# A change to a kernel

A Trainium2 kernel in Tile for eight cores. Each change is traced through the code before it is run; then its result is given, and at the end why.

## The inputs

From the reference program:

~~~python
D_MODEL = 1024
BATCH = 1
SEQ = 256
DEPTH = 1
CHUNK = 64
Q_BLOCK = 128
EPS = 1e-6
N_HEADS = 16
N_KV_HEADS = 4
HEAD_DIM = 64
ROPE_DIM = HEAD_DIM // 4
ROPE_THETA = 500000.0
IDX_HEADS = 8
IDX_DIM = 64
TOPK_MAX = 256
SSD_D_INNER = 2 * D_MODEL
SSD_HEAD_DIM = 64
SSD_HEADS = SSD_D_INNER // SSD_HEAD_DIM
SSD_GROUPS = 4
SSD_STATE = 128
SSD_CONV = 4
SSD_XBC = SSD_D_INNER + 2 * SSD_GROUPS * SSD_STATE
N_EXPERT_GROUPS = 4
EXPERTS_PER_GROUP = 8
EXPERT_TOPK = 2
EXPERT_HIDDEN = 256
Q_W = N_HEADS * HEAD_DIM
KV_W = N_KV_HEADS * HEAD_DIM
IQ_W = IDX_HEADS * IDX_DIM
SPLITS = (Q_W, KV_W, KV_W, IQ_W, IDX_DIM, IDX_HEADS, SSD_D_INNER, SSD_XBC, SSD_HEADS, D_MODEL, D_MODEL)
IN_PROJ_W = sum(SPLITS)
kernel_name = "hybrid_dsa_ssd_hiermoe_block"
~~~

The reference program's inputs, by name, type and shape, before any split over the cores:

~~~text
x: bfloat16 [1, 256, 1024]
attn_norm: bfloat16 [1, 1024]
w_in: bfloat16 [1, 1024, 9320]
q_norm: bfloat16 [1, 64]
k_norm: bfloat16 [1, 64]
idx_k_norm: bfloat16 [1, 64]
conv_w: bfloat16 [1, 4, 3072]
conv_b: bfloat16 [1, 3072]
dt_bias: bfloat16 [1, 32]
a_log: bfloat16 [1, 32]
d_skip: bfloat16 [1, 32]
ssd_norm: bfloat16 [1, 2048]
w_attn_branch: bfloat16 [1, 1024, 1024]
w_ssd_branch: bfloat16 [1, 2048, 1024]
w_out: bfloat16 [1, 1024, 1024]
ffn_norm: bfloat16 [1, 1024]
w_route_group: bfloat16 [1, 1024, 4]
b_route_group: bfloat16 [1, 4]
w_route_expert: bfloat16 [1, 1024, 32]
b_route_expert: bfloat16 [1, 32]
w_gate: bfloat16 [1, 4, 8, 1024, 256]
w_up: bfloat16 [1, 4, 8, 1024, 256]
w_down: bfloat16 [1, 4, 8, 256, 1024]
~~~

## The kernel

This version passes the check below. Parts that the changes do not touch are left out, as marked.

~~~python
import numpy as np
import concourse.bass as bass
from concourse import mybir
from concourse.kernels.custom_comms import mesh
F32 = mybir.dt.float32
BF = mybir.dt.bfloat16
ACT = mybir.ActivationFunctionType
ALU = mybir.AluOpType
AX = mybir.AxisListType
G = [list(range(8))]
C8 = ("core_a", "core_b", "hbm")
NEG = -1.0e30
EPS = 1e-6
CAP = 80
def input_shard_spec():
    return {
        "w_attn_branch": (None, C8, None),
        "w_ssd_branch": (None, C8, None),
        "w_gate": (None, ("core_a", "core_b"), "hbm", None, None),
        "w_up": (None, ("core_a", "core_b"), "hbm", None, None),
        "w_down": (None, ("core_a", "core_b"), "hbm", None, None),
    }
def _tables():
    half = 8
    inv = np.float32(500000.0) ** (-np.arange(half, dtype=np.float32) * np.float32(2.0) / np.float32(16))
    ang = np.arange(256, dtype=np.float32)[:, None] * inv[None, :].astype(np.float32)
    c, s = np.cos(ang.astype(np.float64)), np.sin(ang.astype(np.float64))
# ... lines 28 to 63 left out
    cs4 = np.stack([np.tile(cos_[:, own], (1, 1, 4)) for cos_ in (cos2, sin2)], 2)
# ... lines 65 to 71 left out
    return tab, adm8, cs4.reshape(128, 4096).astype(np.float32), tabb, pair.astype(np.float32), np.tile(np.arange(1, 257), (128, 1))
def kernel(tc, ins, outs):
    nc = tc.nc
    V, S, P, T, Q = nc.vector, nc.scalar, nc.gpsimd, nc.tensor, nc.sync
# ... lines 76 to 89 left out
    with tc.sbuf_pool(name="sb", bufs=1) as sb, tc.sbuf_pool(name="sp_", bufs=12) as sp_, tc.sbuf_pool(name="lp_", bufs=4) as lp_, tc.psum_pool(name="pp", bufs=8) as pp:
        def st(name, shape, dt=F32, tag=None):
            return sb.tile(shape, dt, name=name, tag=tag or name)
        def tm(name, shape, dt=F32):
            n = int(np.prod(shape[1:])) * (4 if dt == F32 else 2)
            assert n <= 2048
            return (lp_ if n > 1024 else sp_).tile(shape, dt, name=name, tag="x")
        def ps(name, dt=F32):
            return pp.tile([128, 512 if dt == F32 else 1024], dt, name=name, tag="b")
# ... lines 99 to 105 left out
        S.dma_start(out=gAb[:], in_=ins["attn_norm"][0].rearrange("(k p) -> p k", p=128))
        S.dma_start(out=tabb[:, 0:128], in_=tabb_d[:, 0:128])
        wi = ins["w_in"][0].rearrange("(k p) n -> p k n", p=128)
        def wload(name, off, n, tag=None):
            w = st(name, [128, 8, n], BF, tag=tag)
            Q.dma_start(out=w[:], in_=wi[:, :, bass.ds(off, n)])
            return w
        gB1 = st("gB1", [128, 3, 64], BF)
        S.dma_start(out=gB1[:, 0, :], in_=ins["idx_k_norm"][:, :].to_broadcast([128, 64]))
# ... lines 115 to 171 left out
        wgu = st("wgu", [128, 4, 2, 8, 256], BF)
        wg = [wgu[:, e, 0] for e in range(4)]
        wu = [wgu[:, e, 1] for e in range(4)]
        def loads0():
            V.memset(wgu[:, :, :, 0, 0:1], 0.0)
            V.memset(wdA[:, 0:2, 0, 0:1], 0.0)
            Q.dma_start(out=rb[:, 0:4], in_=ins["b_route_group"][:, :].to_broadcast([32, 4]))
            Q.dma_start(out=rb[:, 4:36], in_=ins["b_route_expert"][:, :].to_broadcast([32, 32]))
            Q.dma_start(out=wrb[:, :, 0:4], in_=ins["w_route_group"][0].rearrange("(k p) n -> p k n", p=128))
            Q.dma_start(out=wrb[:, :, 4:36], in_=ins["w_route_expert"][0].rearrange("(k p) n -> p k n", p=128))
            for e in range(4):
                for w, nm in ((wg[e], "w_gate"), (wu[e], "w_up")):
                    Q.dma_start(out=w, in_=ins[nm][0, 0, e].rearrange("(k p) n -> p k n", p=128))
            load_d(0)
            load_d(1)
        def load_d(e):
            Q.dma_start(out=wd[e], in_=ins["w_down"][0, 0, e].rearrange("(k p) n -> p k n", p=128))
        def loads1():
            P.memset(wdA[:, 2:4, 0, 0:1], 0.0)
            load_d(2)
            load_d(3)
        def last_trigger():
            return next(i for i in reversed(nc.cur_bb.bb.instructions) if "RemoteDMABroadcast" in type(i).__name__)
        o = 0
        def tb(n):
            nonlocal o
            a = tab[:, o:o + n]; o += n
            return a
        ident, perm, c16, s16, u0, sel, mske, msko = [tb(n) for n in (128, 128, 32, 32, 256, 32, 8, 8)]
        tri = u0[:, 0:128]
        identb, neg2 = tabb[:, 0:128], tabb[:, 128:384]
        sel3 = tabb[0:96, 384:896]
        slt = tabb[:, 896:960]
# ... lines 205 to 212 left out
        def rpow(o_, i_, shape_ap):
            P.tensor_tensor(o_, i_, shape_ap, ALU.pow)
        ET = mybir.EngineType
        def projT(name, lhs):
            p_ = ps(name)
            for k in range(8):
                for hl in range(2):
                    T.matmul(p_[:, 0:256], lhsT=lhs(k), rhs=xhl[:, k, hl, :], start=(k == 0 and hl == 0), stop=(k == 7 and hl == 1))
            return p_
        def projN(p_, t, n, w):
            for k in range(8):
                for hl in range(2):
                    T.matmul(p_[:, 0:n], lhsT=xhl[:, k, hl, t * 128:(t + 1) * 128], rhs=w(k), start=(k == 0 and hl == 0), stop=(k == 7 and hl == 1))
# ... lines 226 to 233 left out
        RS = st("RS", [128, 256])
        cc = c16.rearrange("p (t d) -> p t d", t=2)
        sn = s16.rearrange("p (t d) -> p t d", t=2)
        with tc.manual_schedule(engines={ET.PE, ET.Activation, ET.DVE}):
            V.tensor_copy(gA[:], gAb[:])
            for k2 in range(4):
                tp = ps("tp", BF)
                for kk in range(2):
                    for t in range(2):
                        k = 2 * k2 + kk
                        T.transpose(tp[:, kk * 256 + t * 128:kk * 256 + (t + 1) * 128], xt[:, t, k * 128:(k + 1) * 128], identb)
                for kk in range(2):
                    k = 2 * k2 + kk
                    S.activation(xhl[:, k, 0, :], tp[:, kk * 256:(kk + 1) * 256], ACT.Copy, scale=gA[:, k:k + 1])
                for kk in range(2):
                    k = 2 * k2 + kk
# ... lines 250 to 257 left out
            for t in range(2):
                S.activation(junk[:], xt[:, t, :], ACT.Square, accum_out=ss[:, t:t + 1])
                S.activation(A1[:, t, :], pi[t][:, 0:76], ACT.Copy)
            V.tensor_scalar(ms[:], ss[:], 1.0 / 1024, EPS, op0=ALU.mult, op1=ALU.add)
            V.tensor_scalar(es[:], ms[:], EPS, None, op0=ALU.mult)
# ... lines 263 to 280 left out
            S.activation(hs1[:], hs1[:], ACT.Exp, scale=-0.5)
            S.activation(iqs[:], iqp[:, 0:128], ACT.Copy)
            gBi = st("gBi", [128, 64])
            V.tensor_copy(gBi[:], gB1[:, 0, :])
# ... lines 285 to 304 left out
            V.tensor_tensor(iqT[:], iqt1[:], iqt2[:], ALU.add)
            S.activation(RS[:], rsp[:, 0:256], ACT.Copy)
            pB = projT("xp", lambda k: w_B[:, k, :])
            ikT = st("ikT", [128, 256])
            tq = ps("tq")
            for t in range(2):
                for b in range(2):
                    T.matmul(tq[b * 64:(b + 1) * 64, t * 128:(t + 1) * 128], lhsT=A1[:, t, 0:64], rhs=ident, start=True, stop=True)
            S.activation(ikT[:], tq[:, 0:256], ACT.Copy)
            vp2 = ps("vp2", BF)
            for i in range(4):
                T.transpose(vp2[:, 16 * i:16 * i + 5], rw[:, i * 128:(i + 1) * 128], identb[0:5, 0:5])
            vvc = st("vvc", [128, 4, 5])
            iws = st("iws", [128, 2])
# ... lines 319 to 334 left out
            def cv0(i, p_):
                if p_ is None:
                    V.tensor_tensor(xc[:, i, 3:259], xc[:, i, 3:259], RS[:], ALU.mult)
                else:
                    V.tensor_tensor(xc[:, i, 3:259], p_[:, 0:256], RS[:], ALU.mult)
                acc[i] = tm(f"acc{i}", [128, 256])
                S.activation(acc[i][:], xc[:, i, 0:256], ACT.Identity, scale=vvc[:, i, 0:1], bias=vvc[:, i, 4:5])
            def cvj(i, j):
                V.scalar_tensor_tensor(acc[i][:], xc[:, i, j:j + 256], vvc[:, i, j:j + 1], acc[i][:], op0=ALU.mult, op1=ALU.add)
            def cvt(i):
                th = tm(f"th{i}", [128, 256])
                S.activation(th[:], acc[i][:], ACT.Tanh, scale=0.5)
                return th
            def cvs(i, th):
                V.scalar_tensor_tensor(sc[:, i, :], th[:], 1.0, acc[i][:], op0=ALU.add, op1=ALU.mult)
# ... lines 350 to 366 left out
            pC = ps("xp")
            def cproj(ks):
                for k in ks:
                    for hl in range(2):
                        T.matmul(pC[:, 0:256], lhsT=w_C[:, k, :], rhs=xhl[:, k, hl, :], start=(k == 0 and hl == 0), stop=(k == 7 and hl == 1))
# ... lines 372 to 384 left out
            def rnd(n=1):
                for _ in range(n):
                    V.max(m8[:], wk[:])
                    V.match_replace(wk[:], m8[:], wk[:], -3.0e38)
# ... lines 389 to 414 left out
            A = st("A", [128, 2, 3, 64], tag="A")
            VP = st("VP", [128, 2, 2, 128])
            P.memset(VP[:], 0.0)
            for t in range(2):
                S.activation(A[:, t].rearrange("p h d -> p (h d)"), pq[t][:, 0:192], ACT.Copy)
            sq = tm("sq", [128, 2, 3, 64])
            P.tensor_tensor(sq[:], A[:], A[:], ALU.mult)
            for t in range(2):
                for hh in range(2):
                    S.activation(VP[:, t, hh, hh * 64:hh * 64 + 64], pq[t][:, 192:256], ACT.Copy, scale=rstd[:, t:t + 1])
            S.activation(ar[:], att[0:4, 0:256], ACT.Copy)
            V.max(m8[:], wk[:])
            cvj(3, 1)
# ... lines 428 to 438 left out
            for i in range(2):
                S.activation(xc[:, i, 3:259], px[i][:, 0:256], ACT.Copy)
            V.max(m8[:], wk[:])
            cvs(3, th3)
# ... lines 443 to 445 left out
            MB = st("MB", [128, 2, 256], BF)
# ... lines 447 to 476 left out
        with tc.manual_schedule(engines={ET.PE}):
            vp3 = ps("vp3", BF)
            T.transpose(vp3[:, 0:10], vec[:], identb[0:10, 0:10])
            vv = st("vv", [128, 10])
            V.tensor_copy(vv[:], vp3[:, 0:10])
# ... lines 482 to 484 left out
            for k in range(8):
                T.transpose(op_[:, k * 32:(k + 1) * 32], xo[:, k * 128:(k + 1) * 128], identb[0:32, 0:32])
            S.activation(xoT[:].rearrange("p k q -> p (k q)"), op_[:, 0:256], ACT.Copy)
            zs = st("zs", [128, 2, 256], tag="junk")
            for i in range(2):
# ... lines 490 to 503 left out
            V.tensor_copy(hT[:, 0:2, :].rearrange("p h n -> p (h n)"), tq2[0:64, :])
            S.activation(hT[:, 2, :], tk2[0:64, 0:256], ACT.Copy)
            yap = ps("yap")
            nm_ = st("nm_", [128, 2, 2]); sm_ = st("sm_", [128, 2, 2]); rc_ = st("rc_", [128, 2, 2])
            lps, pes = [], []
            for t in range(2):
                n = 128 * (t + 1)
                lp = ps("lp")
                T.matmul(lp[:, 0:2 * n], lhsT=identb, rhs=MB[:, t, 0:n].unsqueeze(1).to_broadcast([128, 2, n]), start=True, stop=False)
                for h in range(2):
                    T.matmul(lp[:, h * n:(h + 1) * n], lhsT=hT[:, h, t * 128:(t + 1) * 128], rhs=hT[:, 2, 0:n], start=False, stop=h == 1)
                lps.append(lp)
            for t in range(2):
                n = 128 * (t + 1)
                lv = lps[t][:, 0:2 * n].rearrange("p (h n) -> p h n", h=2)
                V.reduce_max(nm_[:, t, :], lv, axis=AX.X)
                V.tensor_scalar(nm_[:, t, :], nm_[:, t, :], -1.0, None, op0=ALU.mult)
                pe = tm(f"pe{t}", [128, 2, n])
                for h in range(2):
                    S.activation(pe[:, h, :], lv[:, h, :], ACT.Exp, bias=nm_[:, t, h:h + 1], accum_out=sm_[:, t, h:h + 1])
                V.reciprocal(rc_[:, t, :], sm_[:, t, :])
                for h in range(2):
                    V.tensor_scalar(pe[:, h, :], pe[:, h, :], rc_[:, t, h:h + 1], None, op0=ALU.mult)
                pes.append(pe)
            Gs = st("Gs", [128, 384])
            gp = ps("gp")
            T.matmul(gp[:, 0:256], lhsT=sc[:, 2, 0:128], rhs=sc[:, 3, :], start=True, stop=True)
            gp2 = ps("gp2")
            T.matmul(gp2[:, 0:128], lhsT=sc[:, 2, 128:256], rhs=sc[:, 3, 128:256], start=True, stop=True)
            S.activation(Gs[:, 0:256], gp[:, 0:256], ACT.Copy, scale=0.25)
            S.activation(Gs[:, 256:384], gp2[:, 0:128], ACT.Copy, scale=0.25)
            Xd = st("Xd", [128, 2, 256], tag="xo")
            for t in range(2):
                xtp = ps("xtp")
                for i in range(2):
                    T.transpose(xtp[:, i * 128:(i + 1) * 128], sc[:, i, t * 128:(t + 1) * 128], ident)
                V.tensor_tensor(Xd[:, t, :].rearrange("p (h d) -> p h d", h=4), xtp[:, 0:256].rearrange("p (h d) -> p h d", h=4), dth[:, t, :].unsqueeze(2).to_broadcast([128, 4, 64]), ALU.mult)
            Dc = st("Dc", [128, 2])
            V.tensor_scalar(Dc[0:64, :], hvf[0:64, 2, 0::2], 0.5, None, op0=ALU.mult)
            V.tensor_scalar(Dc[64:128, :], hvf[64:128, 2, 1::2], 0.5, None, op0=ALU.mult)
            dec4 = st("dec4", [128, 4, 384], tag="xo4")
            for h in range(4):
                bp = ps("bp")
                T.matmul(bp[:, 0:256], lhsT=sel3[:, h * 128:(h + 1) * 128], rhs=a3[:], start=True, stop=False)
                T.matmul(bp[:, 256:384], lhsT=sel3[:, h * 128:(h + 1) * 128], rhs=a3[:, 128:256], start=False, stop=False)
                T.matmul(bp[:, 0:128], lhsT=identb, rhs=neg2[:, 0:128], start=False, stop=False)
                T.matmul(bp[:, 256:384], lhsT=identb, rhs=neg2[:, 0:128], start=False, stop=True)
                S.activation(dec4[:, h, 0:256], bp[:, 0:256], ACT.Exp, bias=nac[:, 0, h:h + 1])
                S.activation(dec4[:, h, 256:384], bp[:, 256:384], ACT.Exp, bias=nac[:, 1, h:h + 1])
            gsx = st("gsx", [128, 2, 8, 32])
            GT = st("GT", [128, 2, 8, 32])
            def gate(a):
                gz = tm(f"gz{a}", [128, 256])
                V.tensor_tensor(gz[:], gpp[:, 0:256], RS[:], ALU.mult)
                S.activation(gsx[:, a].rearrange("p s (t q) -> p t s q", t=2), gz[:].rearrange("p (t s q) -> p t s q", t=2, s=8), ACT.Tanh, scale=0.5)
                mesh.tile_mesh_alltoall_device(tc, GT[:, a], gsx[:, a], "R p S f -> S p R f", replica_groups=G, stream=f"g{a}")
            gpp = ps("gpp")
            pTs = []
            for h in range(2):
                for k in range(4 * h, 4 * h + 4):
                    for hl in range(2):
                        T.matmul(gpp[:, 0:256], lhsT=w_g[:, k, 0, :], rhs=xhl[:, k, hl, :], start=(k == 0 and hl == 0), stop=(k == 7 and hl == 1))
                pt = ps("pt")
                T.transpose(pt[:, 0:128], pes[0][:, h, :], ident)
                T.transpose(pt[:, 128:256], pes[1][:, h, 0:128], ident)
                T.transpose(pt[:, 256:384], pes[1][:, h, 128:256], ident)
                pT = tm(f"pT{h}", [128, 384])
                if h:
                    S.activation(pT[:], pt[:, 0:384], ACT.Copy)
                else:
                    V.tensor_copy(pT[:], pt[:, 0:384])
                pTs.append(pT)
            yS = st("yS", [128, 2, 2, 256], BF)
            ysq = st("ysq", [128, 2, 256], tag="rel")
            def ypart(i):
                yp = ps("yp")
                for h2 in range(2):
                    h = 2 * i + h2
                    dec = dec4[:, h, :]
                    (P if h >= 2 else V).tensor_tensor(dec, dec, Gs[:], ALU.mult)
                    oo = yp[h2 * 64:(h2 + 1) * 64, :]
                    T.matmul(oo[:, 0:256], lhsT=Xd[:, 0, h * 64:(h + 1) * 64], rhs=dec[:, 0:256], start=True, stop=False)
                    T.matmul(oo[:, 128:256], lhsT=Xd[:, 1, h * 64:(h + 1) * 64], rhs=dec[:, 256:384], start=False, stop=True)
                ya_ = tm(f"ya{i}", [128, 256])
                V.scalar_tensor_tensor(ya_[:], sc[:, i, :], Dc[:, i:i + 1], yp[:, 0:256], op0=ALU.mult, op1=ALU.add)
                V.tensor_tensor(ya_[:], ya_[:], zs[:, i, :], ALU.mult)
                S.activation(yS[:, i, 0, :], ya_[:], ACT.Copy, scale=gS[:, i:i + 1])
                P.tensor_tensor(ysq[:, i, :], ya_[:], ya_[:], ALU.mult)
                V.scalar_tensor_tensor(yS[:, i, 1, :], ya_[:], gS[:, i:i + 1], yS[:, i, 0, :], op0=ALU.mult, op1=ALU.subtract)
            ypart(0)
            for h in range(2):
                pT = pTs[h]
                T.matmul(yap[:, 0:256], lhsT=VP[:, 0, h, :], rhs=pT[:, 0:256], start=h == 0, stop=False)
                T.matmul(yap[:, 128:256], lhsT=VP[:, 1, h, :], rhs=pT[:, 256:384], start=False, stop=h == 1)
            yA = st("yA", [128, 2, 256], BF)
            S.activation(yA[:, 0, :], yap[:, 0:256], ACT.Copy)
            V.tensor_tensor(yA[:, 1, :], yap[:, 0:256], yA[:, 0, :], ALU.subtract)
        PR = st("PR", [128, 2, 2, 2, 2, 512], BF, tag="big")
        pw = [[st("pw00", [128, 2, 2, 512], BF, tag="xc"), st("pw01", [128, 2, 2, 512], BF, tag="w_x")],
              [st("pw10", [128, 2, 2, 512], BF, tag="w_z"), st("pw11", [128, 2, 2, 512], BF, tag="xt")]]
        sso = st("sso", [128, 2])
        SSo = st("SSo", [128, 2])
        rk = st("rk", [128, 2])
        sS = st("sS", [128, 2, 2, 16], BF)
        wrf = st("wrf", [128, 8, 36])
        sel16 = slt[:, 0:16]
        m1 = st("m1", [128, 8, 32])
        MG = st("MG", [128, 8, 2, 32], BF)
        mm = st("mm", [128, 8, 32])
        x1 = st("x1", [128, 8, 32])
        h16 = st("h16", [128, 8, 32], BF)
        HT = st("HT", [128, 2, 8, 128], BF, tag="xo4")
        sq1 = tm("sq1", [128, 8, 32])
        hg = tm("hg", [128, 8, 32])
        def partial(b, hf, lhs, w, n, mid=None):
            for t in range(2):
                pp_ = ps("pp_")
                for j in range(n):
                    for hl in range(2):
                        T.matmul(pp_[:], lhsT=lhs(j, hl)[:, t * 128:(t + 1) * 128], rhs=w(j)[:, hf * 512:(hf + 1) * 512], start=(j == 0 and hl == 0), stop=(j == n - 1 and hl == 1))
                d_ = pw[b][hf][:, t]
                S.activation(d_[:, 0, :], pp_[:], ACT.Copy)
                V.tensor_tensor(d_[:, 1, :], pp_[:], d_[:, 0, :], ALU.subtract)
                if t == 0 and mid is not None:
                    mid()
            mesh.tile_mesh_alltoall_device(tc, PR[:, b, hf].rearrange("p t a n -> p (t a n)"), pw[b][hf][:].rearrange("p t a n -> p (t a n)"), "R (S q) f -> S (R q) f", replica_groups=G, stream=f"p{b}{hf}")
        def core_sum(b, hf):
            mp_ = ps("mp_")
            for d in range(4):
                for t in range(2):
                    terms = [(0, sS[:, t, 0, :]), (1, sS[:, t, 0, :]), (0, sS[:, t, 1, :])] if b else [(0, sel16), (1, sel16)]
                    for n, (hl, r_) in enumerate(terms):
                        T.matmul(mp_[:, d * 32 + t * 16:d * 32 + t * 16 + 16], lhsT=PR[:, b, hf, t, hl, d * 128:(d + 1) * 128], rhs=r_, start=n == 0, stop=n == len(terms) - 1)
            dd = slice(hf * 4, hf * 4 + 4)
            mv = mp_[:, 0:128].rearrange("p (d q) -> p d q", d=4)
            V.scalar_tensor_tensor((mm if b else m1)[:, dd, :], GT[:, b, dd, :], 1.0, mv, op0=ALU.add, op1=ALU.mult)
            if b:
                V.tensor_tensor(mm[:, dd, :], mm[:, dd, :], m1[:, dd, :], ALU.add)
                S.activation(MG[:, dd, 0, :], mm[:, dd, :], ACT.Copy)
                V.tensor_tensor(MG[:, dd, 1, :], mm[:, dd, :], MG[:, dd, 0, :], ALU.subtract)
        def warm(n):
            wp = ps("wp")
            for k in range(n):
                T.matmul(wp[:, 0:256], lhsT=xhl[:, 0, 0, 0:128], rhs=xhl[:, 0, 0, :], start=k == 0, stop=k == n - 1)
        rman = tc.manual_schedule(engines={ET.PE, ET.Activation, ET.DVE})
        rman.__enter__()
        if True:
            ypart(1)
            fa = (lambda j, hl: yA[:, hl, :], lambda j: wa, 1)
            fs_ = (lambda j, hl: yS[:, j, hl, :], lambda j: ws[:, j, :], 2)
            partial(0, 0, *fa)
            partial(0, 1, *fa)
            sspp = ps("sspp")
            for t in range(2):
                for i in range(2):
                    T.matmul(sspp[:, t:t + 1], lhsT=ysq[:, i, t * 128:(t + 1) * 128], rhs=ones[:, 0:1], start=i == 0, stop=i == 1)
            V.tensor_copy(sso[:], sspp[:, 0:2])
            mesh.tile_mesh_alltoall_device(tc, SSo[:], sso[:], "R (S q) f -> S (R q) f", replica_groups=G, stream="q")
            partial(1, 0, *fs_)
            gate(0)
            rkp = ps("rkp")
            def rkm():
                T.matmul(rkp[:, 0:2], lhsT=pair[:], rhs=SSo[:], start=True, stop=True)
                V.tensor_scalar(rk[:], rkp[:, 0:2], 1.0 / 512, 4 * EPS, op0=ALU.mult, op1=ALU.add)
                rpow(rk[:], rk[:], mhalf[:, 0:2])
            partial(1, 1, *fs_)
            rkm()
            for t in range(2):
                V.tensor_scalar(sS[:, t, 0, :], sel16, rk[:, t:t + 1], None, op0=ALU.mult)
            for t in range(2):
                V.scalar_tensor_tensor(sS[:, t, 1, :], sel16, rk[:, t:t + 1], sS[:, t, 0, :], op0=ALU.mult, op1=ALU.subtract)
            gpp = projT("gpp", lambda k: w_g[:, k, 1, :])
            gate(1)
            with tc.issue_after(last_trigger()):
                loads1()
            S.activation(wrf[:], wrb[:], ACT.Copy)
            trib = st("trib", [128, 128], BF)
            S.activation(trib[:], tri, ACT.Copy)
            core_sum(0, 0)
            core_sum(0, 1)
            warm(8)
            core_sum(1, 0)
            warm(4)
            core_sum(1, 1)
            xps = [ps("xp1") for _ in range(2)]
            for rh in range(2):
                for dh in range(2):
                    for d in range(4):
                        for R in range(4 * rh, 4 * rh + 4):
                            T.matmul(xps[dh][:, d * 64:(d + 1) * 64], lhsT=wo[:, R, (4 * dh + d) * 128:(4 * dh + d + 1) * 128], rhs=MG[:, R].rearrange("p a q -> p (a q)"), start=(R == 0 and d == 0), stop=(R == 7 and d == 3))
            for dh in range(2):
                dd = slice(4 * dh, 4 * dh + 4)
                xv = xps[dh][:, 0:256].rearrange("p (d a q) -> p d a q", d=4, a=2)
                V.scalar_tensor_tensor(x1[:, dd, :], xv[:, :, 0, :], 0.5, xoT[:, dd, :], op0=ALU.mult, op1=ALU.add)
                V.scalar_tensor_tensor(x1[:, dd, :], xv[:, :, 1, :], 0.5, x1[:, dd, :], op0=ALU.mult, op1=ALU.add)
                V.tensor_tensor(h16[:, dd, :], x1[:, dd, :], gF[:, dd].unsqueeze(2).to_broadcast([128, 4, 32]), ALU.mult)
                mesh.tile_mesh_allgather_device(tc, HT[:, dh], h16[:, dd, :].rearrange("p d q -> p (d q)"), "R p f -> S p R f", replica_groups=G, stream=f"h{dh}")
                S.activation(sq1[:, dd, :], x1[:, dd, :], ACT.Square)
            V.tensor_tensor(hg[:], x1[:], gF.unsqueeze(2).to_broadcast([128, 8, 32]), ALU.mult)
            warm(4)
            htp = ps("htp", BF)
            for d in range(8):
                if d == 4:
                    warm(4)
                T.transpose(htp[0:32, d * 128:(d + 1) * 128], h16[:, d, :], identb)
            htk = st("htk", [32, 1024], BF)
            S.activation(htk[:], htp[0:32, :], ACT.Copy)
            np_ = ps("np_")
            for d in range(8):
                T.matmul(np_[0:32, 0:1], lhsT=sq1[:, d, :], rhs=ones[:, 0:1], start=d == 0, stop=d == 7)
            r1 = st("r1", [32, 1])
            V.tensor_scalar(r1[:], np_[0:32, 0:1], 1.0 / 1024, EPS, op0=ALU.mult, op1=ALU.add)
            rpow(r1[:], r1[:], mhalf[0:32, 0:1])
            rp = ps("rp")
            for d in range(8):
                T.matmul(rp[0:32, 0:36], lhsT=hg[:, d, :], rhs=wrf[:, d, :], start=d == 0, stop=d == 7)
            rd = st("rd", [32, 32])
            V.tensor_scalar(rd[:], ident[0:32, 0:32], r1[:], None, op0=ALU.mult)
            ap0 = ps("ap_")
            for k in range(4):
                T.matmul(ap0[:, 0:256], lhsT=wg[0][:, k, 0:128], rhs=HT[:, 0, :, k * 32:(k + 1) * 32], start=k == 0, stop=False)
            rpb = ps("rpb")
            T.matmul(rpb[:, 0:32], lhsT=ones[0:32, :], rhs=rd[:], start=True, stop=True)
            r1f = st("r1f", [128, 32])
            S.activation(r1f[:], rpb[:, 0:32], ACT.Copy)
        R1 = st("R1", [128, 8, 32], tag="RS")
        mesh.tile_mesh_allgather_device(tc, R1[:], r1f[:], "R p f -> S p R f", replica_groups=G, stream="r")
        lg = st("lg", [32, 36])
        V.scalar_tensor_tensor(lg[:], rp[0:32, 0:36], r1[:], rb[:], op0=ALU.mult, op1=ALU.add)
        gm = st("gm", [32, 4])
        V.reduce_max(gm[:, 0:1], lg[:, 0:4], axis=AX.X)
        V.tensor_scalar(gm[:, 1:2], gm[:, 0:1], -1.0, None, op0=ALU.mult)
        ge = st("ge", [32, 4])
        S.activation(ge[:], lg[:, 0:4], ACT.Exp, bias=gm[:, 1:2], accum_out=gm[:, 2:3])
        goh = st("goh", [32, 4])
        V.tensor_scalar(goh[:], lg[:, 0:4], gm[:, 0:1], NEG, op0=ALU.is_lt, op1=ALU.mult)
        el = st("el", [32, 32])
        V.tensor_tensor(el[:].rearrange("p (g e) -> p g e", g=4), lg[:, 4:36].rearrange("p (g e) -> p g e", g=4), goh[:].unsqueeze(2).to_broadcast([32, 4, 8]), ALU.add)
        t8 = st("t8", [32, 8])
        V.max(t8[:], el[:])
        sm = st("sm", [32, 33], BF)
        V.tensor_copy(sm[:, 32:33], r1[:])
        V.tensor_scalar(sm[:, 0:32], el[:], t8[:, 1:2], None, op0=ALU.is_ge)
        SEL = st("SEL", [128, 2, 33], BF)
        with tc.issue_after(last_trigger()):
          mesh.tile_mesh_allgather_device(tc, SEL[:], sm[:], "R (t p) k -> S (R p) t k", sizes={"t": 2}, replica_groups=G, stream="m")
        HTK = st("HTK", [128, 2, 1024], BF, tag="w_g")
        with tc.issue_after(last_trigger()):
            mesh.tile_mesh_allgather_device(tc, HTK[:], htk[:], "R (t p) k -> S (R p) t k", sizes={"t": 2}, replica_groups=G, stream="t")
        nv = st("nv", [32, 4])
        V.tensor_scalar(nv[:, 0:1], t8[:, 0:1], -1.0, None, op0=ALU.mult)
        S.activation(nv[:, 1:2], t8[:, 1:2], ACT.Exp, bias=nv[:, 0:1])
        V.tensor_scalar(nv[:, 1:2], nv[:, 1:2], 1.0, gm[:, 2:3], op0=ALU.add, op1=ALU.mult)
        V.reciprocal(nv[:, 2:3], nv[:, 1:2])
        V.tensor_scalar(nv[:, 2:3], nv[:, 2:3], 0.5, None, op0=ALU.mult)
        ex = st("ex", [32, 32])
        S.activation(ex[:], el[:], ACT.Exp, bias=nv[:, 0:1])
        cm = st("cm", [32, 32])
        V.scalar_tensor_tensor(cm[:], el[:], t8[:, 1:2], ex[:], op0=ALU.is_ge, op1=ALU.mult)
        cwt = st("cwt", [32, 33])
        V.tensor_scalar(cwt[:, 0:32], cm[:], nv[:, 2:3], None, op0=ALU.mult)
        V.tensor_copy(cwt[:, 32:33], r1[:])
        CW = st("CW", [128, 2, 33])
        mesh.tile_mesh_allgather_device(tc, CW[:], cwt[:], "R (t p) k -> S (R p) t k", sizes={"t": 2}, replica_groups=G, stream="w")
        mkf = st("mkf", [128, 2])
        mkr = st("mkr", [128, 2])
        pos = st("pos", [128, 3])
        cnt = st("cnt", [1, 1], mybir.dt.int32)
        ye0 = st("ye0", [128, 2, 1024], BF, tag="ws")
        p01 = st("p01", [128, 2, CAP], BF)
        p1r = st("p1r", [128, 2, CAP], BF)
        ptT = st("ptT", [128, 2, 128], BF)
        dcb = st("dcb", [128, 2, 512], BF, tag="w_B")
        a0 = st("a0", [128, 2, 256], BF)
        R1f = R1[:].rearrange("p r q -> p (r q)")
        def gate_up(e, f, first=None):
            pr = []
            for w in (wg[e], wu[e]):
                ap_ = first or ps("ap_")
                ks = range(4, 8) if first else range(8)
                first = None
                for k in ks:
                    T.matmul(ap_[:, 0:256], lhsT=w[:, k, f * 128:(f + 1) * 128], rhs=HT[:, k // 4, :, (k % 4) * 32:(k % 4 + 1) * 32], start=k == 0, stop=k == 7)
                pr.append(ap_)
            return pr
        def tok(ap):
            return ap.rearrange("p (r t q) -> p r t q", r=8, t=2)
        def act_a(pr, e, f):
            gg = tm(f"eg{e}{f}", [128, 256])
            V.tensor_tensor(gg[:], pr[0][:, 0:256], R1f, ALU.mult)
            th = tm(f"eth{e}{f}", [128, 256])
            S.activation(th[:], gg[:], ACT.Tanh, scale=0.5)
            return gg, th
        def act_b(gg, th, pr, a, f):
            V.scalar_tensor_tensor(th[:], th[:], 1.0, gg[:], op0=ALU.add, op1=ALU.mult)
            V.tensor_tensor(a[:, f, :].rearrange("p (t r q) -> p r t q", t=2, r=8), tok(th[:]), tok(pr[1][:, 0:256]), ALU.mult)
        def down(e, a, t, hf):
            dn_ = ps("dn")
            for f in range(2):
                T.matmul(dn_[:], lhsT=a[:, f, t * 128:(t + 1) * 128], rhs=wd[e][:, f, hf * 512:(hf + 1) * 512], start=f == 0, stop=f == 1)
            return dn_
        def weights(sfx):
            cwo = st(f"cwo{sfx}", [128, 2, 4])
            V.tensor_copy(cwo[:], CW[:, :, bass.ds(pidv * 4, 4)])
            cwr = st(f"cwr{sfx}", [128, 2, 4])
            V.tensor_tensor(cwr[:], cwo[:], CW[:, :, 32:33].to_broadcast([128, 2, 4]), ALU.mult)
            return cwo, cwr
        pr0 = gate_up(0, 0, ap0)
        pr1 = gate_up(0, 1)
        a00 = act_a(pr0, 0, 0)
        V.reduce_max(mkb[:, 2:4], SEL[:, :, bass.ds(pidv * 4 + 1, 3)], axis=AX.X)
        warm(8)
        pc = ps("pc")
        T.matmul(pc[:, 0:3], lhsT=trib[:], rhs=mkb[:, 2:5], start=True, stop=False)
        T.matmul(pc[:, 0:3], lhsT=onesb[:], rhs=mkb[:, 1:4], start=False, stop=False)
        T.matmul(pc[:, 0:3], lhsT=onesb[:], rhs=mkb[:, 0:3], start=False, stop=True)
        a01 = act_a(pr1, 0, 1)
        V.tensor_tensor(mkr[:], mkb[:, 2:4], SEL[:, :, 32], ALU.mult)
        V.tensor_copy(cnt[:], pc[0:1, 2:3])
        V.tensor_copy(pos[:], pc[:, 0:3])
        act_b(*a00, pr0, a0, 0)
        for t in range(2):
            V.tensor_scalar(p1r[:, t, :], iob[:, 0:CAP], pos[:, t:t + 1], mkr[:, t:t + 1], op0=ALU.is_equal, op1=ALU.mult)
        act_b(*a01, pr1, a0, 1)
        V.tensor_copy(mkf[:], mkb[:, 2:4])
        warm(8)
        rman.__exit__(None, None, None)
        ENG = (ET.PE, ET.Activation, ET.DVE)
        cv = nc.values_load(cnt[0:1, 0:1], engines=ENG, min_val=0, max_val=256)
        po = [st("po0", [128, 2, 512], BF, tag="xc"), st("po1", [128, 2, 512], BF, tag="w_x")]
        PO = [st("PO0", [128, 2, 512], BF, tag="w_z"), st("PO1", [128, 2, 512], BF, tag="xt")]
        with tc.If(cv > CAP) as cmp_:
            _, cwr = weights("o")
            yacc = st("yacc", [128, 2, 1024], tag="xhl")
            for e in range(4):
                if e:
                    a = st("aov", [128, 2, 256], BF)
                    for f in range(2):
                        pr = gate_up(e, f)
                        act_b(*act_a(pr, e, f), pr, a, f)
                else:
                    a = a0
                for t in range(2):
                    for hf in range(2):
                        hs = slice(hf * 512, (hf + 1) * 512)
                        dn_ = down(e, a, t, hf)
                        if e == 0:
                            V.tensor_scalar(yacc[:, t, hs], dn_[:], cwr[:, t, e:e + 1], None, op0=ALU.mult)
                        else:
                            V.scalar_tensor_tensor((po[hf][:, t, :] if e == 3 else yacc[:, t, hs]), dn_[:], cwr[:, t, e:e + 1], yacc[:, t, hs], op0=ALU.mult, op1=ALU.add)
        with cmp_.Else():
            with tc.manual_schedule(engines={ET.PE, ET.Activation, ET.DVE}):
                hs_ = st("hs_", [128, 8, CAP], BF, tag="wa")
                for kh in range(2):
                    g_ = ps("g_")
                    for k in range(4):
                        for t in range(2):
                            T.matmul(g_[:, k * CAP:(k + 1) * CAP], lhsT=HTK[:, t, (4 * kh + k) * 128:(4 * kh + k + 1) * 128], rhs=p1r[:, t, :], start=t == 0, stop=t == 1)
                    o_ = hs_[:, 4 * kh:4 * kh + 4, :].rearrange("p k n -> p (k n)")
                    if kh:
                        V.tensor_copy(o_, g_[:, 0:4 * CAP])
                    else:
                        S.activation(o_, g_[:, 0:4 * CAP], ACT.Copy)
                cwo, cwr = weights("m")
                cwb = st("cwb", [128, 2, 4], BF)
                V.tensor_copy(cwb[:], cwo[:])
                for t in range(2):
                    V.tensor_scalar(p01[:, t, :], iob[:, 0:CAP], pos[:, t:t + 1], mkf[:, t:t + 1], op0=ALU.is_equal, op1=ALU.mult)
                for t in range(2):
                    for hf in range(2):
                        hs = slice(hf * 512, (hf + 1) * 512)
                        dn_ = down(0, a0, t, hf)
                        if hf:
                            V.tensor_scalar(ye0[:, t, hs], dn_[:], cwr[:, t, 0:1], None, op0=ALU.mult)
                        else:
                            S.activation(ye0[:, t, hs], dn_[:], ACT.Copy, scale=cwr[:, t, 0:1])
                dc = []
                def inject(hf):
                    for t in range(2):
                        scs[t, hf] = ps("sc_")
                        T.matmul(scs[t, hf][:], lhsT=identb, rhs=ye0[:, t, hf * 512:(hf + 1) * 512], start=True, stop=False)
                cws = st("cws", [128, 3, CAP], tag="w_C")
                acts = {}
                for e in range(1, 5):
                    if e < 4:
                        u_ = ps("u_")
                        for f in range(2):
                            for gi, w in enumerate((wg[e], wu[e])):
                                c0 = (2 * f + gi) * CAP
                                for k in range(8):
                                    T.matmul(u_[:, c0:c0 + CAP], lhsT=w[:, k, f * 128:(f + 1) * 128], rhs=hs_[:, k, :], start=k == 0, stop=k == 7)
                        if e == 1:
                            c_ = ps("c_")
                            for j in range(3):
                                for t in range(2):
                                    T.matmul(c_[:, j * CAP:(j + 1) * CAP], lhsT=cwb[:, t, j + 1:j + 2].to_broadcast([128, 128]), rhs=p01[:, t, :], start=t == 0, stop=t == 1)
                            tp_ = ps("tp_", BF)
                            for t in range(2):
                                T.transpose(tp_[0:CAP, t * 128:(t + 1) * 128], p01[:, t, :], identb)
                            S.activation(cws[:].rearrange("p e n -> p (e n)"), c_[:, 0:3 * CAP], ACT.Copy)
                            for i in range(2):
                                dc.append(ps("dc"))
                        uv = u_[:, 0:4 * CAP].rearrange("p (f g n) -> p f g n", f=2, g=2)
                        th = tm(f"ct{e}", [128, 2, CAP])
                        S.activation(th[:], uv[:, :, 0, :], ACT.Tanh, scale=0.5)
                        V.scalar_tensor_tensor(th[:], th[:], 1.0, uv[:, :, 0, :], op0=ALU.add, op1=ALU.mult)
                        V.tensor_tensor(th[:], th[:], uv[:, :, 1, :], ALU.mult)
                        a = st(f"ac{e}", [128, 2, CAP], BF)
                        V.tensor_tensor(a[:], th[:], cws[:, e - 1, :].unsqueeze(1).to_broadcast([128, 2, CAP]), ALU.mult)
                        acts[e] = a
                        if e == 2:
                            S.activation(ptT[0:CAP].rearrange("p t n -> p (t n)"), tp_[0:CAP, 0:256], ACT.Copy)
                    if e == 4:
                        scs = {}
                        inject(0)
                    if e > 1:
                        for hf in range(2):
                            for f in range(2):
                                T.matmul(dc[hf][0:CAP, :], lhsT=acts[e - 1][:, f, :], rhs=wd[e - 1][:, f, hf * 512:(hf + 1) * 512], start=e == 2 and f == 0, stop=e == 4 and f == 1)
                inject(1)
                S.activation(dcb[0:CAP, 0, :], dc[0][0:CAP, :], ACT.Copy)
                V.tensor_copy(dcb[0:CAP, 1, :], dc[1][0:CAP, :])
                for hf in range(2):
                    for t in range(2):
                        T.matmul(scs[t, hf][:], lhsT=ptT[0:CAP, t, :], rhs=dcb[0:CAP, hf, :], start=False, stop=True)
                    S.activation(po[hf][:, 0, :], scs[0, hf][:], ACT.Copy)
                    V.tensor_copy(po[hf][:, 1, :], scs[1, hf][:])
        with tc.manual_schedule(engines={ET.PE, ET.Activation, ET.DVE}):
            for hf in range(2):
                mesh.tile_mesh_alltoall_device(tc, PO[hf][:].rearrange("p t n -> p (t n)"), po[hf][:].rearrange("p t n -> p (t n)"), "R (S q) f -> S (R q) f", replica_groups=G, stream=f"o{hf}")
            fo = st("fo", [32, 1024], BF)
            fps = []
            for hf in range(2):
                fp = ps("fp")
                for d in range(4):
                    T.matmul(fp[0:32, d * 128:(d + 1) * 128], lhsT=x1[:, hf * 4 + d, :], rhs=ident, start=d == 0, stop=False)
                fps.append(fp)
            FO = st("FO", [32, 2, 8, 512], BF, tag="big")
            ov = out.rearrange("(t r q) n -> t q r n", t=2, r=8)
            for hf in range(2):
                fp = fps[hf]
                for t in range(2):
                    T.matmul(fp[0:32, :], lhsT=slt[:, t * 32:(t + 1) * 32], rhs=PO[hf][:, t, :], start=False, stop=t == 1)
                hs = slice(hf * 512, (hf + 1) * 512)
                if hf:
                    S.activation(fo[:, hs], fp[0:32, :], ACT.Copy)
                else:
                    V.tensor_copy(fo[:, hs], fp[0:32, :])
                mesh.tile_mesh_allgather_device(tc, FO[:, hf], fo[:, hs], "R p f -> S p R f", replica_groups=G, stream=f"f{hf}")
                for t in range(2):
                    Q.dma_start(out=ov[t][:, :, hs], in_=FO[t * 16:(t + 1) * 16, hf])
~~~

## The check

Each version is built for the chip and then run in the instruction-level simulator with its race detector on. The run must end, and the outputs must be finite and agree with the reference within bounds. A version can fail by a data race, a semaphore race, a deadlock, NaN or inf, wrong values, a read of memory that it has not written, or a refusal by the build. The simulator fills memory that was never written with NaN and refuses most reads of bytes that still belong to an earlier tile. Tile gives a tile its slot at its first write; tiles of one tag take their slots in the order in which the code first writes them, while other ready work may be reordered; a deadlock over slots is found when the kernel is built.

## Change 1, to the kernel above

~~~diff
--- before.py
+++ after.py
@@ -701,13 +701,6 @@
                 S.activation(sq1[:, dd, :], x1[:, dd, :], ACT.Square)
             V.tensor_tensor(hg[:], x1[:], gF.unsqueeze(2).to_broadcast([128, 8, 32]), ALU.mult)
             warm(4)
-            htp = ps("htp", BF)
-            for d in range(8):
-                if d == 4:
-                    warm(4)
-                T.transpose(htp[0:32, d * 128:(d + 1) * 128], h16[:, d, :], identb)
-            htk = st("htk", [32, 1024], BF)
-            S.activation(htk[:], htp[0:32, :], ACT.Copy)
             np_ = ps("np_")
             for d in range(8):
                 T.matmul(np_[0:32, 0:1], lhsT=sq1[:, d, :], rhs=ones[:, 0:1], start=d == 0, stop=d == 7)
@@ -717,6 +710,12 @@
             rp = ps("rp")
             for d in range(8):
                 T.matmul(rp[0:32, 0:36], lhsT=hg[:, d, :], rhs=wrf[:, d, :], start=d == 0, stop=d == 7)
+            htp = ps("htp", BF)
+            for d in range(8):
+                if d == 4:
+                        T.transpose(htp[0:32, d * 128:(d + 1) * 128], h16[:, d, :], identb)
+            htk = st("htk", [32, 1024], BF)
+            S.activation(htk[:], htp[0:32, :], ACT.Copy)
             rd = st("rd", [32, 32])
             V.tensor_scalar(rd[:], ident[0:32, 0:32], r1[:], None, op0=ALU.mult)
             ap0 = ps("ap_")
@@ -809,24 +808,29 @@
             V.tensor_tensor(cwr[:], cwo[:], CW[:, :, 32:33].to_broadcast([128, 2, 4]), ALU.mult)
             return cwo, cwr
         pr0 = gate_up(0, 0, ap0)
-        pr1 = gate_up(0, 1)
         a00 = act_a(pr0, 0, 0)
         V.reduce_max(mkb[:, 2:4], SEL[:, :, bass.ds(pidv * 4 + 1, 3)], axis=AX.X)
-        warm(8)
+        pr1 = [ps("ap_") for _ in range(2)]
+        def half(i, ks):
+            for k in ks:
+                T.matmul(pr1[i][:, 0:256], lhsT=(wg, wu)[i][0][:, k, 128:256], rhs=HT[:, k // 4, :, (k % 4) * 32:(k % 4 + 1) * 32], start=k == 0, stop=k == 7)
+        half(0, range(8))
+        half(1, range(4))
         pc = ps("pc")
         T.matmul(pc[:, 0:3], lhsT=trib[:], rhs=mkb[:, 2:5], start=True, stop=False)
         T.matmul(pc[:, 0:3], lhsT=onesb[:], rhs=mkb[:, 1:4], start=False, stop=False)
         T.matmul(pc[:, 0:3], lhsT=onesb[:], rhs=mkb[:, 0:3], start=False, stop=True)
         a01 = act_a(pr1, 0, 1)
         V.tensor_tensor(mkr[:], mkb[:, 2:4], SEL[:, :, 32], ALU.mult)
+        half(1, range(4, 8))
         V.tensor_copy(cnt[:], pc[0:1, 2:3])
         V.tensor_copy(pos[:], pc[:, 0:3])
-        act_b(*a00, pr0, a0, 0)
         for t in range(2):
             V.tensor_scalar(p1r[:, t, :], iob[:, 0:CAP], pos[:, t:t + 1], mkr[:, t:t + 1], op0=ALU.is_equal, op1=ALU.mult)
+        act_b(*a00, pr0, a0, 0)
         act_b(*a01, pr1, a0, 1)
         V.tensor_copy(mkf[:], mkb[:, 2:4])
-        warm(8)
+        warm(4)
         rman.__exit__(None, None, None)
         ENG = (ET.PE, ET.Activation, ET.DVE)
         cv = nc.values_load(cnt[0:1, 0:1], engines=ENG, min_val=0, max_val=256)
~~~

### Trace

1. Hunks in order.
(a) The first hunk deletes the `htp` block: the PSUM tile `htp`, eight transposes with a `warm(4)` at `d == 4`, the SBUF tile `htk` [32, 1024] BF, and the `S.activation` that fills it.
(b) The second hunk puts `htp` and `htk` back after the `rp` matmuls. The `warm(4)` is gone, and the `T.transpose` line is now inside `if d == 4:`. It touches pool `pp` tag `b` and tile `htk`.
(c) The third hunk replaces `pr1 = gate_up(0, 1)` with two explicit `ap_` tiles and a helper `half`. It splits the up product around the `pc` group, drops one `warm(8)`, moves `act_b(*a00, ...)` behind the `p1r` loop, and turns the last `warm(8)` into `warm(4)`.

2. Hunk (a), removed block. Which reads depended on its place? `htk` is next read by `mesh.tile_mesh_allgather_device(tc, HTK[:], htk[:], ...)`, well after the new position. Between the old and new places stand the `np_` matmuls, `r1`, `rpow` and the `rp` matmuls. These read `sq1`, `ones`, `hg` and `wrf`, and none reads `htp` or `htk`. The removed `warm(4)` wrote only its own `wp` tile, which nothing reads. The move by itself is harmless.

3. Hunk (b), loop by hand. The new code is
`for d in range(8):` / `if d == 4:` / `T.transpose(htp[0:32, d * 128:(d + 1) * 128], h16[:, d, :], identb)`.
d = 0: the condition is false and nothing is issued. d = 1, 2, 3: the same. d = 4: one transpose goes to `htp[0:32, 512:640]`. d = 5, 6, 7: nothing. In the old code the transpose stood at loop level, so all eight blocks 0:128 to 896:1024 were written. The only instruction left writes bf16 columns 512 to 639, which is bytes 1024 to 1279 of a 2048-byte bank.

4. Who reads those columns? `S.activation(htk[:], htp[0:32, :], ACT.Copy)` reads `htp[0:32, 0:1024]`, all 2048 bytes on 32 partitions. Bytes 0 to 1023 and 1280 to 2047 have no writer under the name `htp`. Is there any other writer? The name is created by `htp = ps("htp", BF)` immediately before the loop, and `ps` takes a fresh tile from `pp`; no memset and no other matmul names it. The tile also gets its slot, at the d = 4 transpose, so the read is not stopped for lack of a slot.

5. Could the transpose itself fill the rest? The Trainium skill's PSUM page says a PE transpose of 2-byte elements overwrites pair by pair and clears the bank's has_written bits, not the data. With unit step, an even count of 128 and a 4-byte-aligned start at byte 1024, each element lands at its own address. The remaining bytes keep whatever the bank held.

6. What does the bank hold? Pool `pp` has eight slots, and long before this point `tp`, `pp_`, `mp_`, `wp`, `xp1`, `np_` and `rp` have cycled through them. So the slot given to `htp` carries an earlier tile's bytes, for instance fp32 products of a `pp_` tile that fills all 512 columns. The simulator refuses this read of bytes that still belong to an earlier tile; if some bytes of the bank had never been written they would be NaN. Either way 896 of the 1024 columns are not the data of `htp`. The read is unconditional and on every core.

7. Is the read ordered, and does the build let it through? The activation overlaps the d = 4 write, so it has a real dependency on the transpose. Shapes agree: [32, 1024] to [32, 1024], source bf16 in PSUM, destination bf16 in SBUF, an allowed ScalarE read. Nothing in operand rules blocks it, so the failure comes from the run.

8. Consequence if it were not stopped: `htk` would go through stream `t` into `HTK`, whose columns are `lhsT` in the `g_` matmuls with `p1r`. All k blocks except k = 4 would be garbage, so `hs_` and the expert results would be wrong. This is later than the read in step 4.

9. Hunk (c), PSUM slots. Does the new order deadlock? Tiles live near `pc`: `rp` (held until `lg`, which is earlier on DVE), `pr0` two, `pr1` two, `pc`. That is six at most against eight. First writes follow the order `pr1[0]`, `pr1[1]`, `pc`, the code order. No cycle arises: `pc` waits on `mkb`, which waits on `SEL`, which does not depend on `pr1`.

10. Hunk (c), the split accumulation. `half(0, range(8))` has start at k = 0 and stop at k = 7. `half(1, range(4))` starts at k = 0 in another bank, the three `pc` matmuls run with `start=True` in a third bank, and then `half(1, range(4, 8))` continues. Does the `pc` start clear the bits of `pr1[1]`? The skill's zero region is the one 2 KiB bank of the output, and each `ps` tile fills its own bank. The partial sum of `pr1[1]` stays intact.

11. Are the operands those of `gate_up(0, 1)`? `(wg, wu)[i][0][:, k, 128:256]` equals `w[:, k, f*128:(f+1)*128]` with f = 1, and the `HT` slice is identical. `act_a(pr1, 0, 1)` reads only `pr1[0]`, complete by then. `act_b(*a01, pr1, ...)` reads `pr1[1]` after k = 7 in code order, so the tracked dependency covers it.

12. Moved `act_b(*a00, pr0, a0, 0)`: it reads the tiles `eg00` and `eth00` and `pr0[1]`, and writes `a0[:, 0, :]`. `p1r` needs only `pos`, `mkr` and `iob`. `pos` is written before the loop and `mkr` before that. `a0` is first read by `down`, later. The `tm` tiles held are four of twelve, as earlier. The names `ap_` and `half` collide with nothing read later in this scope; `half` inside `_tables` is local there. Hunk (c) closes.

13. Weighing. Hunk (c) and the relocation are sound. One fault is certain on every schedule: the full-width copy of `htp` after a single 128-column transpose. It is met at the ScalarE copy, before the values can spread to an output. Wrong values or NaN would only be the consequence if the read were permitted. The forecast is a failure by a read of bytes that `htp` never wrote.

Verdict before the run: it reads memory that it has not written, or goes out of bounds (chance of passing: 2 in 100).

### Result

The version read memory that it had not written, or went out of bounds.

~~~text
concourse.bass_interp.WorkerFailure: Worker process crashed during simulation: 1 (exit code 1), 2 (exit code 1), 3 (exit code 1), 4 (exit code 1), 5 (exit code 1), 6 (exit code 1), 7 (exit code 1), 8 (exit code 1)
Worker 1 raised RuntimeError: Attempt to read data for psum tensor htp_1269 (id: 68) accessed memory that's potentially conflicting with
- pp__953 (line 98, id: 51)
- mp__1064 (line 98, id: 58)
~~~

## Trying a fix

Steps 3 and 4 of the trace found this fault: the transpose under `if d == 4:` runs once, while `S.activation(htk[:], htp[0:32, :], ACT.Copy)` reads all 1024 columns. The message names that tile, `htp_1269`, and as earlier owners of its bytes `pp__953` and `mp__1064`, both allocated at line 98.

~~~diff
--- before.py
+++ after.py
@@ -713,6 +713,5 @@
             htp = ps("htp", BF)
             for d in range(8):
-                if d == 4:
-                        T.transpose(htp[0:32, d * 128:(d + 1) * 128], h16[:, d, :], identb)
+                T.transpose(htp[0:32, d * 128:(d + 1) * 128], h16[:, d, :], identb)
             htk = st("htk", [32, 1024], BF)
             S.activation(htk[:], htp[0:32, :], ACT.Copy)
~~~

With the condition gone, eight transposes write columns 0 to 1023 of `htp` on 32 partitions, exactly what the copy reads. The block keeps its later place and stays without its `warm(4)`. Eight PSUM slots are enough for `xp1`, `np_`, `rp`, `htp`, `ap_`, `rpb` in their order. The remaining risk is a second fault in the split `pr1` products, which the first stop hid; their slices, flags and banks match the old ones, so a pass is likely. Chance of passing: 93 in 100.

The patched version passed the check.

The pass confirms that eight transposes cover the full-width copy, and the slots held at the build and the split products in the simulator; the patched version was not run on a chip. The patch cures the fault and adds no extra order. It gives up only the condition `if d == 4:`, and the block's later place and the dropped `warm(4)` remain. Hunk (c) was run only together with the moved block. No other printed place shows the same slip.

## Why change 1 failed

The deciding rule is the simulator's, given with the check: it refuses most reads of bytes that still belong to an earlier tile, and the ScalarE copy of `htp` is such a read. Before the change the transpose at loop level wrote every column that the copy reads.

A chip would be harmed too. By the Trainium skill's PSUM page, a transpose clears the bank's bits and not its data, so stale bytes stay readable. They would go through `htk` and `HTK` into the `g_` matmuls whenever the `Else` arm is taken.

The trace in hindsight. The forecast of a failure by such a read was right, and steps 3 and 4 decided it.

Step 6 gave an earlier `pp_` tile as its example and listed `mp_` among the earlier users of the slots; the message names both.

Step 10 is false in "the three `pc` matmuls run with `start=True`": only the first has `start=True`, the other two have `start=False`. The bank argument stands, since `pc` is its own tile.

Step 6 also lists `rp` among tiles that "have cycled through them", but `rp` is still live there, as `lg` reads it later.

The pass of the patched version settles the doubts closed in steps 9 to 12: at the build those on slots, in the simulator those on the split accumulation and the moved `act_b`.

To carry over. When a block with a loop is moved or its body re-indented, run the loop trip by trip and compare the bytes written to each new tile with the bytes that later instructions read from it.
